# Two-layer modulated transformer backbone with four-branch mixers and gated FFN

A Trainium2 kernel in Tile, and a series of changes to it. Each change is traced through the code, then its result is given.

Each of two layers runs a mixer with four branches (grouped-query attention A and C, latent attention B, pooling D), an output projection with post-norm and residual, and a gated FFN whose 22 hidden blocks are handled in two halves of 11. Activations and weights are split into a high and a low part, and `gemm` adds three products of these parts in PSUM banks taken by `pg` and `pa`. TensorE multiplies and transposes, ScalarE and VectorE evacuate, split and normalise, GpSimd takes the power -1/2, and DMA queues load the weights. The modulation columns, except indices 0 and 1 of layer 0, which `ada_first` makes, come from the generator `ada_cols`, which `tick` advances while weights load and which is drained where its results are due. Tile orders every reader after its writer and hands a slot of a tag on only after the last access of the tile that holds it.

## The inputs

The reference program's inputs, by name, type and shape:

~~~text
x: float32 [1, 256, 1024]
c: float32 [1, 1024]
ctx: float32 [1, 256, 1024]
c_ctx: float32 [1024]
ada_w: float32 [2, 1024, 6144]
ada_b: float32 [2, 6144]
mix_pre_g: float32 [2, 1024]
mix_post_g: float32 [2, 1024]
ffn_pre_g: float32 [2, 1024]
ffn_post_g: float32 [2, 1024]
w_in: float32 [2, 1024, 5792]
a_qn_g: float32 [2, 64]
a_kn_g: float32 [2, 64]
b_qa_g: float32 [2, 256]
b_kva_g: float32 [2, 128]
b_w_qb: float32 [2, 256, 384]
b_w_kvb: float32 [2, 128, 512]
c_sink: float32 [2, 4]
d_w_pool: float32 [2, 4, 64, 64]
d_scale: float32 [2, 256]
w_branch: float32 [2, 4, 256, 1024]
w_out: float32 [2, 1024, 1024]
w_ffn1: float32 [2, 1024, 2816]
w_ffn3: float32 [2, 1024, 2816]
w_ffn2: float32 [2, 2816, 1024]
~~~

## The kernel

This version passes the check below. Parts that the changes do not touch are left out, as marked.

~~~python
from contextlib import ExitStack
import numpy as np
import concourse.bass as bass
import concourse.tile as tile
from concourse import mybir
F = mybir.dt.float32
R = mybir.dt.float32r
BF = mybir.dt.bfloat16
AF = mybir.ActivationFunctionType
ALU = mybir.AluOpType
AX = mybir.AxisListType
D = 1024
NK = 8
LAYERS = 2
D_FF = 2816
NF = D_FF // 128
C_QA, C_KA, C_QBA, C_KVBA, C_QC, C_KC, C_U, C_G = 0, 256, 512, 768, 928, 1184, 1440, 1696
EPS = 1e-6
WB = 8
RB = 4
TB = 2
HB = 3
ZT = 2
PN = 0
OF = 2
FB = 28
GB = 4
PB = 2
FZ = (0, 2, 0, 0, 1)
FILL = (2.0, 1.8)
RATE = (0.3, 0.45, 0.9, 1.0)
CUT = (3, 6)
XPOS = (1, 0)
PUMP = ((0, 20, 2.5, 2.5, 7.5, 15), (15, 0, 30, 20, 2.5, 0))
NEG = -1e30
def shape_tables():
    t = np.arange(256)
    row, col = (t // 64).astype(np.float32), (t % 64).astype(np.float32)
    def rope(rot):
        n = rot // 4
        inv = np.float32(10000.0) ** (-np.arange(n, dtype=np.float32) / np.float32(n))
        ang = np.concatenate([row[:, None] * inv, col[:, None] * inv], axis=-1).astype(np.float32)
        c, s = np.cos(ang).astype(np.float32), np.sin(ang).astype(np.float32)
        return np.concatenate([c, c, -s, s], axis=-1)
    def tok(a):
        return np.ascontiguousarray(a.reshape(2, 128, -1).transpose(1, 0, 2))
    r64, r32 = tok(rope(64)), tok(rope(32))
# ... lines 48 to 59 left out
class Backbone:
    def __init__(self, tc, ctx, d):
        self.tc, self.nc, self.d = tc, tc.nc, d
        p = lambda name, bufs=1, **k: ctx.enter_context(tc.tile_pool(name=name, bufs=bufs, **k))
# ... lines 64 to 71 left out
        self.H = [tuple(self.hp.tile([128, 512], R, tag=f"h{k}{x}", name="h") for x in "hl") for k in range(NK)]
        self.head = {}
    def act(self, out, in_, func=AF.Copy, **k):
        return self.nc.scalar.activation(out, in_, func, **k)
    def tt(self, out, a, b, op):
        return self.nc.vector.tensor_tensor(out=out, in0=a, in1=b, op=op)
    def ts(self, out, a, s1, s2=None, op0=ALU.mult, op1=ALU.add):
        if s2 is None:
            return self.nc.vector.tensor_scalar(out=out, in0=a, scalar1=s1, scalar2=None, op0=op0)
        return self.nc.vector.tensor_scalar(out=out, in0=a, scalar1=s1, scalar2=s2, op0=op0, op1=op1)
    def stt(self, out, a, s, b, op0, op1):
        return self.nc.vector.scalar_tensor_tensor(out=out, in0=a, scalar=s, in1=b, op0=op0, op1=op1)
    def split(self, h, l, src, scale=None):
        if scale is None:
            self.act(h, src)
            self.tt(l, src, h.bitcast(F), ALU.subtract)
        else:
            self.act(h, src, scale=scale)
            self.stt(l, src, scale, h.bitcast(F), ALU.mult, ALU.subtract)
    def sm(self, n, tag):
        return self.small.tile([128, n], F, tag=tag, name=tag)
    def pow_half(self, v, n, tag):
        r = self.sm(n, "r" + tag)
        self.nc.gpsimd.tensor_tensor(out=r, in0=v, in1=self.mhalf[:, 0:n], op=ALU.pow)
        return r
    def rstd(self, ss, n, n_el, tag):
        v = self.sm(n, "v" + tag)
        self.ts(v, ss, 1.0 / n_el, EPS)
        return self.pow_half(v, n, tag)
    def wpair(self):
        return tuple(self.wp.tile([128, 512], R, tag=x, name=x, bufs=WB) for x in ("wh", "wl"))
    def wload(self, src, nk, n, pair=None):
        raw = self.wp.tile([128, 1024], F, tag="raw", name="raw", bufs=RB)
        rv = raw[:, 0:nk * n].rearrange("p (k n) -> p k n", k=nk)
        self.nc.sync.dma_start(rv, src)
        out, step = [], 512 // n
        for k0 in range(0, nk, step):
            m = min(step, nk - k0)
            h, l = (pair or self.wpair)()
            self.split(h[:, 0:m * n], l[:, 0:m * n], rv[:, k0:k0 + m].rearrange("p k n -> p (k n)"))
            out += [(h[:, i * n:(i + 1) * n], l[:, i * n:(i + 1) * n]) for i in range(m)]
            self.tick()
        return out
    def tick(self):
        self.due += self.rate
        while self.due >= 1:
            self.due -= 1
            next(self.bg, None)
    def background(self, g, rate):
        self.bg, self.rate, self.due = g, rate, 0.0
    def wunit(self, w, c0, n, k0=0, nk=NK, pair=None):
        v = w.rearrange("(k p) n -> p k n", p=128)
        out = []
        step = 1024 // n
        for k in range(k0, k0 + nk, step):
            m = min(step, k0 + nk - k)
            out += self.wload(v[:, k:k + m, c0:c0 + n], m, n, pair)
        return out
    def gemm(self, jobs, nk):
        for k in range(nk):
            for ps, lhs, rhs, opens in jobs:
                (ah, al), (bh, bl) = lhs[k], rhs[k]
                mm, last = self.nc.tensor.matmul, k == nk - 1
                mm(ps, ah, bh, start=k == 0 and opens, stop=False, skip_group_check=True)
                mm(ps, ah, bl, start=False, stop=False, skip_group_check=True)
                mm(ps, al, bh, start=False, stop=last, skip_group_check=True)
    def gemm1(self, ps, lhs, rhs):
        self.gemm([(ps, lhs, rhs, True)], len(lhs))
    def tr(self, out, in_):
        k = in_.shape[0]
        self.nc.tensor.transpose(out, in_, self.ident[0:k, 0:k])
    def pg(self):
        return self.psg.tile([128, 512], F, tag="g", name="g")
    def pa(self):
        return self.psa.tile([128, 512], F, tag="a", name="a")
    def setup(self):
        nc, d, c = self.nc, self.d, self.const
        t = lambda shape, name, dt=F: c.tile(shape, dt, name=name, tag=name)
        self.ident = t([128, 128], "ident")
        cin = self.tp.tile([16, 128], F, tag="cin", name="cin")
# ... lines 152 to 155 left out
        ones = self.tp.tile([128, 128], F, tag="ones", name="ones")
# ... lines 157 to 169 left out
    def vectors(self, l):
        d, c, g = self.d, self.const, self.nc.sync.dma_start
        vin = self.tp.tile([85, 128], F, tag=f"vin{l}", name="vin")
# ... lines 173 to 181 left out
        col = c.tile([128, 85], F, tag=f"cols{l}", name="cols")
# ... lines 183 to 186 left out
    def tables(self):
        nc, d, c, g = self.nc, self.d, self.const, self.nc.sync.dma_start
        t = lambda shape, name, dt=F: c.tile(shape, dt, name=name, tag=name)
        self.r64, self.r32 = t([128, 2, 128], "r64"), t([128, 2, 64], "r32")
        g(self.r64, d["rope64"])
        g(self.r32, d["rope32"])
        mf = self.tp.tile([128, 2, 128], F, tag="mf", name="mf")
        g(mf, d["mask"])
        self.mask, self.identb = t([128, 2, 128], "mask", BF), t([128, 128], "identb", BF)
        nc.vector.tensor_copy(self.mask, mf)
        nc.vector.tensor_copy(self.identb, self.ident)
    def layer_consts(self, l):
        nc, d, c = self.nc, self.d, self.const
        t = lambda shape, name, dt=F: c.tile(shape, dt, name=name, tag=name)
        g = nc.gpsimd.dma_start
        gk = t([128, 2, 64], "gk")
        g(gk[:, 0], d["a_qn_g"][l].partition_broadcast(128))
        g(gk[:, 1], d["a_kn_g"][l].partition_broadcast(128))
        self.gk = gk
        self.rg = t([128, 2, 2, 128], "rg")
        for tt in range(2):
            self.tt(self.rg[:, tt, :, 0:64], gk, self.r64[:, tt:tt + 1, 0:64].to_broadcast([128, 2, 64]), ALU.mult)
            for a, b in ((0, 32), (32, 0)):
                self.tt(self.rg[:, tt, :, 64 + a:96 + a], gk[:, :, b:b + 32],
                        self.r64[:, tt:tt + 1, 64 + a:96 + a].to_broadcast([128, 2, 32]), ALU.mult)
        self.sink, self.nsink = t([128, 4], "sink"), t([128, 4], "nsink")
        g(self.sink, d["c_sink"][l].partition_broadcast(128))
        self.ts(self.nsink, self.sink, -1.0)
        wpl = t([128, 2, 128], "wpl")
        nc.vector.memset(wpl, 0.0)
        for i in range(4):
            o = 64 * (i % 2)
            g(wpl[o:o + 64, i // 2, o:o + 64], d["d_w_pool"][l, i])
        self.wpl = wpl
    def ada_first(self, load, vec):
        w = self.d["ada_w"][0].rearrange("(k p) n -> p k n", p=128)
        raw = {}
        for h in range(2):
            for k in range(0, NK, 2):
                for j in range(2):
                    t = self.tp.tile([128, 2, 512], F, tag="ada", name="ada", bufs=16)
# ... lines 228 to 233 left out
        for j in range(2):
            for s in range(2):
                self.mod[0, j, s] = self.const.tile([128, NK], F, tag=f"ada0{j}{s}", name="adac")
        def add(j, h, x, y):
            c = slice(4 * h, 4 * h + 4)
            for s in range(2):
                o = self.mod[0, j, s][:, c]
                self.tt(o, x[:, :, s], o if y is None else y[:, c], ALU.add)
        v = self.vsums()
        for h in range(2):
            cut = (CUT[h], 0)
            ps = [self.pg() for j in range(2)]
            acc = [self.ap_.tile([128, 512], F, tag="acc", name="acc", bufs=2) for s in range(2)]
# ... lines 247 to 260 left out
            for j in range(2):
                row = self.tp.tile([128, 512], F, tag="row", name="row", bufs=4)
# ... lines 263 to 268 left out
    def vsums(self):
        return self.small.tile([128, 2, 32], F, tag="vsum", name="vsum", bufs=2)
    def ada_step(self, acc, raw, s, k, first):
        if k == 0:
            first(acc, raw, self.cs[:, s, 0:1])
        else:
            self.stt(acc, raw, self.cs[:, s, k:k + 1], acc, ALU.mult, ALU.add)
    def quad_sums(self, v, acc, tr):
        self.nc.vector.transpose(tr, acc)
        self.nc.vector.reduce_sum(v, tr.rearrange("p (a b) -> p a b", b=32), axis=AX.X)
    def fold_quads(self, ps, v):
        n = v.shape[1] * v.shape[2] // 4
        for i in range(4):
            self.nc.tensor.matmul(ps[32 * i:32 * i + 32, 0:n], self.quads,
                                  v.rearrange("p s (k i) -> p i s k", i=4)[:, i], start=True, stop=True)
    def ada_cols(self, l, j, streams):
        out = {s: self.const.tile([128, NK], F, tag=f"ada{l}{j}{s}", name="adac") for s in streams}
        self.mod.update({(l, j, s): out[s] for s in streams})
        w = self.d["ada_w"][l].rearrange("(k p) n -> p k n", p=128)
        v = self.vsums()
        def load(h, k):
            raw = self.wp.tile([128, 1024], F, tag="raw", name="araw", bufs=RB)
            c = slice(j * D + h * 512, j * D + h * 512 + 512)
            self.nc.sync.dma_start(raw.rearrange("p (k n) -> p k n", k=2), w[:, k:k + 2, c])
            return raw
        pairs = [(h, k) for h in range(2) for k in range(0, NK, 2)][1:]
        ahead = load(0, 0)
        yield
        for h in range(2):
            acc = {s: self.ap_.tile([128, 512], F, tag="acc", name="acc", bufs=2) for s in streams}
            for k in range(NK):
                if k % 2 == 0:
                    raw = ahead
                x = raw[:, k % 2 * 512:k % 2 * 512 + 512]
                for s in streams:
                    self.ada_step(acc[s], x, s, k, lambda o, x, c: self.act(o, x, scale=c))
                if k % 2 and pairs:
                    ahead = load(*pairs.pop(0))
                if k < NK - 1:
                    yield
            for i, s in enumerate(streams):
                self.quad_sums(v[:, s, 16 * h:16 * h + 16], acc[s], raw[:, i * 512:i * 512 + 512])
            yield
        yield
        ps = self.pa()
        self.fold_quads(ps, v[:, streams[0]:streams[-1] + 1])
        for i, s in enumerate(streams):
            self.tt(out[s], ps[:, 8 * i:8 * i + 8], self.cols[l]["ada"][:, j * NK:j * NK + 8], ALU.add)
    def ab(self, l, which, s, cs=(slice(0, NK),)):
        o = {"mix": 0, "ffn": 3}[which]
        sc = self.mod[l, o + 1, s]
        for c in cs:
            self.stt(sc[:, c], sc[:, c], 1.0, self.cols[l][which][:, c], ALU.add, ALU.mult)
        return sc, self.mod[l, o, s]
    def gate_rows(self, l, which, streams, bank):
        out = {}
        j, post = {"mix": (2, "mixp"), "ffn": (5, "ffnp")}[which]
        for s in streams:
            g = out[s] = self.tp.tile([128, D], F, tag="G", name="G", bufs=2)
            col = self.mod[l, j, s]
            self.tt(col, col, self.cols[l][post], ALU.mult)
            parts = [self.small.tile([128, NK], dt, tag="gc" + n, name="gc" + n) for dt, n in ((R, "h"), (R, "l"))]
            self.split(parts[0], parts[1], col)
            for h in range(2):
                ps = bank()
                for i, p in enumerate(parts):
                    dg = self.wp.tile([128, 512], R, tag="wl" if i else "wh", name="dg", bufs=WB)
# ... lines 336 to 344 left out
    def normed(self, x, ss, out):
        v = self.sm(1, "vn")
        self.ts(v, ss[:, 0:1], ss[:, 1:2], EPS, ALU.add, ALU.add)
        r = self.pow_half(v, 1, "n")
        for h in range(2):
            c = slice(h * 512, h * 512 + 512)
            self.ts(out[:, c], x[:, c], r)
    def turn_in(self, t, x, pss, ks):
        for k in ks:
            if k not in pss:
                pss[k] = self.pa()
            for i in range(2):
                o = i * 256 + t * 128
                self.tr(pss[k][:, o:o + 128], x[:, (k + i) * 128:(k + i + 1) * 128])
    def modulated(self, s, pss, ab, h):
        a, b = ab
        c = slice(s * 256, s * 256 + 256)
        for k, ps in pss.items():
            for i in range(2):
                t = self.tp.tile([128, 256], F, tag="hm", name="hm", bufs=HB)
                src = ps[:, i * 256:(i + 1) * 256]
                sc, bi = a[:, k + i:k + i + 1], b[:, k + i:k + i + 1]
                if i:
                    self.ts(t, src, sc, bi)
                else:
                    self.act(t, src, AF.Identity, scale=sc, bias=bi)
                self.split(h[k + i][0][:, c], h[k + i][1][:, c], t)
    def squares(self, x, junk, tag="ssn"):
        ss = self.sm(2, tag)
        for h in range(2):
            c = slice(h * 512, h * 512 + 512)
            self.act(junk[:, c], x[:, c], AF.Square, scale=1 / 32, accum_out=ss[:, h:h + 1])
        return ss
    def postnorm(self, u, ssp, x, square=True):
        v = self.sm(1, "vp")
        self.ts(v, ssp[:, 0:1], ssp[:, 1:2], EPS, ALU.add, ALU.add)
        r = self.pow_half(v, 1, "p")
        ss = self.sm(2, "ssn")
        for h in range(2):
            c = slice(h * 512, h * 512 + 512)
            self.stt(x[:, c], u[:, c], r, x[:, c], ALU.mult, ALU.add)
            if square:
                self.act(u[:, c], x[:, c], AF.Square, scale=1 / 32, accum_out=ss[:, h:h + 1])
        return ss
    def cols_of(self, h, c):
        return [(a[:, c], b[:, c]) for a, b in h]
    def tok(self, s, t):
        return slice(s * 256 + t * 128, s * 256 + t * 128 + 128)
    def group(self):
        return self.qp.tile([128, 5, 512], R, tag="grp", name="grp", bufs=GB)
    def tok_gemm(self, h, w, n, order, nk):
        out = {}
        for grp in order:
            jobs = []
            for s in grp:
                ps = self.pg()
                for t in range(2):
                    out[s, t] = ps[:, 256 * t:256 * t + n]
                    jobs.append((out[s, t], self.cols_of(h, self.tok(s, t)), w, t == 0))
            self.gemm(jobs, nk)
        return out
    def wide_gemm(self, h, w, nk, tiles, bank):
        pss = {k: bank() for k in tiles}
        self.gemm([(ps, self.cols_of(h, self.tok(*k)), w, True) for k, ps in pss.items()], nk)
        return pss
    def last_gemm(self, h, w, nk, tiles, evac, chain, turn):
        for i, k in enumerate(tiles):
            ps = self.pg()
            self.gemm([(ps, self.cols_of(h, self.tok(*k)), w, True)], nk)
            evac(1, {k: ps})
            chain(k)
            if 0 < i < 3:
                turn(tiles[i - 1])
        return [lambda k=k: turn(k) for k in tiles[min(2, len(tiles) - 1):]]
    def z_unit(self, l, c0, n, hs, streams):
        w = self.wunit(self.d["w_in"][l], c0, n)
        return self.tok_gemm(hs, w, n, [streams], NK).items()
    def put_v(self, grps, s, t, ps):
        o = (2 * s + t) * 128
        for g, grp in enumerate(grps):
            v = grp[:, 4, o:o + 128]
            self.split(v[:, 0:64], v[:, 64:128], ps[:, g])
    def z_gqa(self, l, kind, cq, hs, qs):
        zq = {(s, t): self.qp.tile([128, 6, 64], F, tag="zq", name="zq", bufs=4) for s in (0, 1) for t in range(2)}
        for (s, t), ps in self.head.pop("q", None) or self.z_unit(l, cq, 256, hs, qs):
            self.act(zq[s, t][:, 0:4].rearrange("p a b -> p (a b)"), ps)
        yield FZ[3]
        grps = [self.group() for _ in range(2)]
        for g in grps:
            self.nc.gpsimd.memset(g[64:128, 3].bitcast(F), 0.0)
        for (s, t), ps in self.z_unit(l, cq + 256, 256, hs, (0, 1)):
            z = zq[s, t]
            self.act(z[:, 4:6].rearrange("p a b -> p (a b)"), ps[:, 0:128])
            self.put_v(grps, s, t, ps[:, 128:256].rearrange("p (g d) -> p g d", g=2))
            h0 = 0 if s in qs else 4
            zz = z[:, h0:6]
            n = 6 - h0
            if kind == "A":
                sq = self.qp.tile([128, 6, 64], F, tag="zt", name="zsq", bufs=ZT)
                self.tt(sq[:, 0:n], zz, zz, ALU.mult)
                ss = self.sm(8, "ssq")
                self.nc.vector.reduce_sum(ss[:, 0:n], sq[:, 0:n], axis=AX.X)
                r = self.rstd(ss[:, 0:n], n, 64, "q")
                self.tt(zz, zz, r.unsqueeze(2).to_broadcast([128, n, 64]), ALU.mult)
                if s == 1:
                    for a, b, j in ((h0, 4, 0), (4, 6, 1)):
                        if b > a:
                            self.tt(z[:, a:b], z[:, a:b], self.gk[:, j:j + 1].to_broadcast([128, b - a, 64]), ALU.mult)
            if s == 0:
                parts = ((0, 4, self.rg[:, t, 0:1]), (4, 6, self.rg[:, t, 1:2])) if kind == "A" else ((0, 6, self.r64[:, t:t + 1]),)
                self.rope(z, parts, 64)
            yield FZ[4]
        self.zq, self.grps = zq, grps
# ... lines 458 to 476 left out
    def rope(self, z, parts, n):
        h = n // 2
        t2 = self.qp.tile([128, 6, 64], F, tag="zt", name="zt", bufs=ZT)
        for a, b, tab in parts:
            w = b - a
            bc = lambda x, m: x.to_broadcast([128, w, m])
            self.tt(t2[:, a:b, 0:h], z[:, a:b, h:n], bc(tab[:, :, n:n + h], h), ALU.mult)
            self.tt(t2[:, a:b, h:n], z[:, a:b, 0:h], bc(tab[:, :, n + h:2 * n], h), ALU.mult)
            self.tt(z[:, a:b, 0:n], z[:, a:b, 0:n], bc(tab[:, :, 0:n], n), ALU.mult)
        a, b = parts[0][0], parts[-1][1]
        self.tt(z[:, a:b, 0:n], z[:, a:b, 0:n], t2[:, a:b, 0:n], ALU.add)
    def scores(self, kind, grp, a, qc, kc):
        if kind == "B":
            q = lambda i: grp[0:96, i, qc]
            k = lambda i: grp[0:96, 2 + i, kc]
            return [(q(0), k(0)), (q(0), k(1)), (q(1), k(0))]
        return [(grp[:, a, qc], grp[:, 2, kc]), (grp[:, a, qc], grp[:, 3, kc])]
    def soft(self, kind, grp, a, head, s, qt):
        nc = self.nc
        scale = 96 ** -0.5 if kind == "B" else 0.125
        kc = slice(256, 512) if s else slice(0, 512)
        nk = kc.stop - kc.start
        ps = self.pa()
        mms = self.scores(kind, grp, a, self.tok(s, qt), kc)
        masked = kind == "C" and s == 0
        for i, (x, y) in enumerate(mms):
            nc.tensor.matmul(ps[:, 0:nk], x, y, start=i == 0, stop=i == len(mms) - 1 and not masked)
        if masked:
            m0 = 128 - 128 * qt
            nc.tensor.matmul(ps[:, m0:m0 + 128], self.identb, self.mask[:, qt], start=False, stop=True)
        nm = self.sm(1, "nm")
        nc.vector.reduce_max(nm, ps[:, 0:nk], axis=AX.X)
        if kind == "C":
            self.ts(nm, nm, -scale, self.nsink[:, head:head + 1], ALU.mult, ALU.min)
        else:
            self.ts(nm, nm, -scale)
        p = self.qp.tile([128, 512], F, tag="p", name="p", bufs=PB)[:, 0:nk]
        sm = self.sm(1, "sume")
        self.act(p, ps[:, 0:nk], AF.Exp, scale=scale, bias=nm, accum_out=sm)
        if kind == "C":
            e = self.sm(1, "esink")
            self.act(e, self.sink[:, head:head + 1], AF.Exp, bias=nm)
            self.tt(sm, sm, e, ALU.add)
        ri = self.sm(1, "rinv")
        nc.vector.reciprocal(ri, sm)
        if (2 * head + qt) % 4 < PN:
            self.act(p, p, scale=ri)
        else:
            self.ts(p, p, ri)
        return p
    def attend(self, kind, heads, ot, streams):
# ... lines 528 to 530 left out
        def turn(u, p):
            i, s, qt = u
            nkt = p.shape[1] // 128
            if qt == 0:
                self.pt = [self.qp.tile([128, 4, 256], R, tag=n, name=n, bufs=2) for n in ("pth", "ptl")]
            ps = self.pa()
            for k in range(nkt):
                self.tr(ps[:, k * 128:(k + 1) * 128], p[:, k * 128:(k + 1) * 128])
            w = slice(qt * 128, qt * 128 + 128)
            self.split(self.pt[0][:, 0:nkt, w], self.pt[1][:, 0:nkt, w], ps[:, 0:nkt * 128].rearrange("p (k q) -> p k q", q=128))
            return self.pt
        def values(u, pt):
# ... lines 543 to 552 left out
            if e == 0:
                f[s] = self.qp.tile([128, 256], F, tag="of", name="of", bufs=OF)
# ... lines 555 to 577 left out
    def o_tiles(self):
        return [self.qp.tile([128, 2, 512], R, tag="o", name="o", bufs=4) for _ in range(2)]
    def z_mla(self, l, hs, qs):
# ... lines 581 to 586 left out
        raw = self.wp.tile([128, 1024], F, tag="raw", name="raw", bufs=RB)
# ... lines 588 to 594 left out
        raw = self.wp.tile([128, 1024], F, tag="raw", name="raw", bufs=RB)
# ... lines 596 to 601 left out
        kvl = self.qp.tile([128, 512], R, tag="kvl", name="kvl")
        qT = [(qT4[:, 0], qT4[:, 1]), (qT4[:, 2], qT4[:, 3]), (qT4[:, 4], kvl)]
        def latents(ps, s, t, parts):
            m = len(parts)
            ss = self.sm(2, "ssl")
            for i, (o, n, _, _) in enumerate(parts):
                sq = self.qp.tile([128, 256], F, tag="zt", name="lsq", bufs=ZT)
# ... lines 609 to 613 left out
            for i, (o, n, slot, gains) in enumerate(parts):
                y = self.qp.tile([128, 256], F, tag="of", name="zl", bufs=OF)
# ... lines 616 to 627 left out
        for (s, t), ps in pss.items():
            latents(ps, s, t, [(256, 128, 2, cols["kva"])] + ([(0, 256, 0, cols["qa"])] if s in qs else []))
            z = zr[s, t] = self.qp.tile([128, 5, 32], F, tag="zr", name="zr", bufs=4)
# ... lines 631 to 644 left out
        self.mla = wq, wk, lat, zr
    def qk_mla(self, pair, qs):
        wq, wk, lat, zr = self.mla
        grps = [self.group() for _ in range(2)]
# ... lines 649 to 663 left out
        for e in range(2):
            g = grps[e]
            self.split(g[64:96, 0, 0:n], g[64:96, 1, 0:n], pq[32 * e:32 * e + 32, 0:n])
            self.split(g[64:96, 2], g[64:96, 3], pk[0:32])
        vm = slice(256 + pair * 128, 256 + pair * 128 + 128)
        ps = self.pa()
        for s in (0, 1):
            for t in range(2):
                c = self.tok(s, t)
                self.gemm([(ps[:, c], [lat(2, c)], [(wk[0][:, vm], wk[1][:, vm])], s + t == 0)], 1)
                self.put_v(grps, s, t, ps[:, c].rearrange("p (g d) -> p g d", g=2))
        return [(grps[e], 0, 2 * pair + e) for e in range(2)]
    def z_pool(self, l, hs, streams):
        band = self.qp.tile([128, 5, 512], F, tag="grp", name="band", bufs=GB)
        bv = band.rearrange("p a b -> p (a b)")[:, 0:2048].rearrange("p (g t n) -> p g t n", g=4, t=2)
        self.nc.gpsimd.dma_start(bv, self.d["pool"])
        u = {}
        for (s, t), ps in self.head.pop("u", None) or self.tok_gemm(hs, self.first_w, 256, [streams], NK).items():
            u[s, t] = self.qp.tile([128, 256], F, tag="zq", name="u", bufs=4)
            self.act(u[s, t], ps)
        self.u = u, bv
    def pool(self, l, streams, ot):
        nc = self.nc
        u, bv = self.u
        for s in streams:
            c = slice(s * 256, s * 256 + 256)
            for pair in range(2):
                ps = self.pa()
                for e in range(2):
                    g = 2 * pair + e
                    for t in range(2):
                        nc.tensor.matmul(ps[64 * e:64 * e + 64, 0:256], u[s, t][:, g * 64:g * 64 + 64], bv[:, g, t],
                                         start=t == 0, stop=t == 1)
                pm = self.qp.tile([128, 256], F, tag="of", name="pm", bufs=OF)
                self.act(pm, ps[:, 0:256])
                ps = self.pa()
                nc.tensor.matmul(ps[:, 0:256], self.wpl[:, pair], pm, start=True, stop=True)
                self.split(ot[0][:, pair, c], ot[1][:, pair, c], ps[:, 0:256], scale=self.cols[l]["ds"][:, pair:pair + 1])
    def gates(self, l, b, hs, streams, ot, m, first, mT):
# ... lines 703 to 706 left out
        for cb in range(4):
# ... lines 708 to 712 left out
            for f in range(2):
                th.append(self.qp.tile([128, 512], F, tag="th", name="th", bufs=TB)[:, 0:n])
# ... lines 715 to 730 left out
    def mixer(self, l, xs, hs, streams):
        tc = self.tc
        with ExitStack() as st:
            self.qp = self.tp = st.enter_context(tc.tile_pool(name=f"mix{l}", bufs=1))
# ... lines 735 to 737 left out
            def fill():
                for j, (b, name) in enumerate(((3, "D"), (0, "A"), (1, "B"), (2, "C"))):
                    while name not in done:
                        yield None
                    if not m:
                        t = [self.mp.tile([128, D], F, tag="m", name="m", bufs=4) for _ in range(NK * n // D)]
                        m.extend(t[f * n // D][:, f * n % D:f * n % D + n] for f in range(NK))
                    if j == 3:
                        mT.extend(self.H)
                    yield from self.gates(l, b, hs, streams, ots[name], m, j == 0, mT if j == 3 else None)
                    spent.add(name)
            done, spent, gen, left = set(), set(), fill(), [0.0]
            def run(main):
                for t in main:
                    left[0] += t
                    while left[0] > 0:
                        c = next(gen)
                        if c is None:
                            break
                        left[0] -= c
            def o_tiles(after):
                while after not in spent:
                    left[0] -= next(gen)
                return self.o_tiles()
            def drain(g):
                for _ in g:
                    pass
            def heads(grps, hs_):
                return [(grps[h // 2], h % 2, h) for h in hs_]
            def pump(t):
                run([t])
            P = PUMP[l]
            for x in "DA":
                ots[x] = self.o_tiles()
            self.z_pool(l, hs, streams)
            run(self.z_gqa(l, "A", C_QA, hs, streams))
            self.pool(l, streams, ots["D"])
            done.add("D")
            pump(P[0])
            mla = self.z_mla(l, hs, streams)
            run([next(mla)])
            ga = self.qk_gqa(streams)
            pump(P[1])
            run(mla)
            pump(P[2])
            self.rate = RATE[1]
            run(self.attend("A", heads(ga, range(4)), ots["A"], streams))
            done.add("A")
            b0 = self.qk_mla(0, streams)
            pump(P[3])
            ots["B"] = o_tiles("D")
            run(self.attend("B", b0, ots["B"], streams))
            b1 = self.qk_mla(1, streams)
            run(self.z_gqa(l, "C", C_QC, hs, streams))
            pump(P[4])
            run(self.attend("B", b1, ots["B"], streams))
# ... lines 794 to 801 left out
        with ExitStack() as st:
            self.tp = st.enter_context(tc.tile_pool(name=f"out{l}", bufs=1))
# ... lines 804 to 807 left out
            ys = {k: self.tp.tile([128, D], F, tag="y", name="y", bufs=4) for k in tiles}
            ssp = {k: self.sm(2, "sspp") for k in tiles}
            tps = {s: {} for s in streams}
            def evac(cb, pss):
                c = slice(cb * 512, cb * 512 + 512)
                for k, ps in pss.items():
                    sq = self.tp.tile([128, 512], F, tag="sq2", name="sq2", bufs=2)
                    self.act(sq, ps, AF.Square, scale=1 / 32, accum_out=ssp[k][:, cb:cb + 1])
                    self.tt(ys[k][:, c], ps, g1[k[0]][:, c], ALU.mult)
            def chain(k):
                x = xs[k[0]][k[1]]
                self.normed(x, self.postnorm(ys[k], ssp[k], x), ys[k])
            def turn(k):
                s, t = k
                self.turn_in(t, ys[k], tps[s], range(0, NK, 2))
                if t == 1:
                    self.modulated(s, tps[s], ab2[s], self.H)
            pair = lambda: tuple(self.tp.tile([128, 512], R, tag="o" + x, name="o" + x, bufs=NK) for x in "hl")
            evac(0, self.wide_gemm(mT, self.wunit(self.d["w_out"][l], 0, 512), NK, tiles, self.pa))
            w = self.wunit(self.d["w_out"][l], 512, 512, pair=pair)
            drain(self.bg)
            ab2 = {s: self.ab(l, "ffn", s) for s in streams}
            if l == 0:
                for s in streams:
                    xs[s] = self.load_x(s)
            left = self.last_gemm(mT, w, NK, tiles, evac, chain, turn)
            self.ffn_head(l, streams, left)
    def ffn_head(self, l, streams, left):
        if len(streams) == 1:
            left.pop(0)()
            return
        us = [self.wunit(self.d[n][l], 0, 256) for n in ("w_ffn1", "w_ffn3")]
        pss = [[self.pg() for _ in range(2)] for _ in us]
        for s in streams:
            c = slice(s * 256, s * 256 + 256)
            for w, ps in zip(us, pss):
                self.gemm([(ps[f][:, c], self.cols_of(w, slice(f * 128, f * 128 + 128)), self.cols_of(self.H, c), s == 0)
                           for f in range(2)], NK)
                if left:
                    left.pop(0)()
        self.head["ffn"] = pss
    def mixer_head(self, l, streams, left):
        for x, c in (("u", C_U), ("q", C_QA)):
            self.head[x] = self.z_unit(l, c, 256, self.H, streams)
            if left:
                left.pop(0)()
    def load_x(self, s, queue=None):
        src = self.d["ctx" if s else "x"][0]
        out = []
        for t in range(2):
            x = self.mp.tile([128, D], F, tag="m", name="x", bufs=4)
            (queue or self.nc.gpsimd).dma_start(x, src[t * 128:(t + 1) * 128])
            out.append(x)
        return out
    def ffn(self, l, xs, streams, after, turn, then, square=True):
        tc = self.tc
        n = 256 * len(streams)
        w1, w3, w2 = self.d["w_ffn1"][l], self.d["w_ffn3"][l], self.d["w_ffn2"][l]
        st = ExitStack()
        fp = self.tp = st.enter_context(tc.tile_pool(name=f"ffn{l}", bufs=1))
        g2 = None
        tiles = [(s, t) for s in streams for t in range(2)]
        ys = {k: fp.tile([128, D], F, tag="y", name="y", bufs=4) for k in tiles}
        ssp = {k: self.sm(2, "sspp") for k in tiles}
        hn = self.cols_of(self.H, slice(0, n))
        fs = lambda w, f: [(x[:, f * 128:f * 128 + 128], y[:, f * 128:f * 128 + 128]) for x, y in w]
        pair = lambda: tuple(fp.tile([128, 512], R, tag="G2", name="g2", bufs=FB) for _ in range(2))
        head = self.head.pop("ffn", None)
        half = NF // 2
        for f0 in (0, half):
            G = []
            for fb in range(f0, f0 + half, 2):
                nf = min(2, f0 + half - fb)
                for j, w in enumerate((w1, w3)):
                    if fb == 0 and head:
                        ps = head[j]
                    else:
                        wu = self.wunit(w, fb * 128, nf * 128)
                        ps = [self.pg()[:, 0:n] for _ in range(nf)]
                        self.gemm([(ps[f], fs(wu, f), hn, True) for f in range(nf)], NK)
                    if w is w1:
                        ths = []
                        for f in range(nf):
                            th = fp.tile([128, 512], F, tag="th", name="th", bufs=TB)[:, 0:n]
                            self.act(th, ps[f], AF.Tanh, scale=0.5)
                            self.stt(th, th, 1.0, ps[f], ALU.add, ALU.mult)
                            ths.append(th)
                for f in range(nf):
                    self.stt(ths[f], ths[f], 0.5, ps[f], ALU.mult, ALU.mult)
                    gh, gl = (x[:, 0:n] for x in pair())
                    self.split(gh, gl, ths[f])
                    G.append((gh, gl))
                if g2 is None and f0:
                    g2 = self.gate_rows(l, "ffn", streams, self.pa)
            def evac(cb, pss):
                c = slice(cb * 512, cb * 512 + 512)
                for k, ps in pss.items():
                    y = ys[k][:, c]
                    if f0 == 0:
                        self.act(y, ps)
                    else:
                        self.tt(y, ps, y, ALU.add)
                        sq = fp.tile([128, 512], F, tag="sq2", name="sq2", bufs=2)
                        self.act(sq, y, AF.Square, scale=1 / 32, accum_out=ssp[k][:, cb:cb + 1])
                        self.tt(y, y, g2[k[0]][:, c], ALU.mult)
# ... lines 913 to 916 left out
        for _ in self.bg:
            pass
        def chain(k):
            after(k, ys[k], self.postnorm(ys[k], ssp[k], xs[k[0]][k[1]], square))
        then(self.last_gemm(G, w, half, tiles, evac, chain, lambda k: turn(k, ys[k])))
        st.close()
    def run(self):
        tc = self.tc
        self.mod = {}
        xs, both = {}, (0, 1)
        def ada_all(l, js, streams):
            for j in js:
                yield from self.ada_cols(l, j, streams)
        self.background(iter(()), 0)
        with tc.tile_pool(name="start", bufs=1) as self.tp:
            self.setup()
            self.cols = {}
            vec = [self.vectors(l) for l in range(LAYERS)]
            tmp = {s: [self.tp.tile([128, D], F, tag="xs", name="xs", bufs=4) for _ in range(2)] for s in both}
            first = self.ada_first(lambda: xs.update({s: self.load_x(s, self.nc.sync) for s in both}), vec[0])
            next(first)
            for s in both:
                for t in range(2):
                    self.normed(xs[s][t], self.squares(xs[s][t], tmp[s][t]), tmp[s][t])
            next(first)
            for h in range(2):
                for s in both:
                    ab = self.ab(0, "mix", s, (slice(4 * h, 4 * h + 4),))
                    pss = {}
                    for t in range(2):
                        self.turn_in(t, tmp[s][t], pss, (4 * h, 4 * h + 2))
                    self.modulated(s, pss, ab, self.H)
                if not h:
                    self.first_w = self.wunit(self.d["w_in"][0], C_U, 256)
            self.tables()
            self.layer_consts(0)
            for _ in vec[1]:
                pass
        self.background(ada_all(0, (2, 3, 4), both), RATE[0])
        self.mixer(0, xs, self.H, both)
        tps = {s: {} for s in both}
        def after(k, y, ss):
            self.normed(xs[k[0]][k[1]], ss, y)
        def turn(k, y):
            s, t = k
            self.turn_in(t, y, tps[s], range(0, NK, 2))
            if t == 1:
                self.modulated(s, tps[s], self.ab(1, "mix", s), self.H)
        def steps():
            yield from ada_all(0, (5,), both)
            yield from ada_all(1, (0, 1), both)
            yield from ada_all(1, (2, 3, 4), (0,))
        self.background(steps(), RATE[3])
        self.ffn(0, xs, both, after, turn, lambda left: self.mixer_head(1, (0,), left))
        self.layer_consts(1)
        self.mixer(1, xs, self.H, (0,))
        self.background(ada_all(1, (5,), (0,)), RATE[3])
        def store(k, y, ss):
            s, t = k
            for h in range(2):
                c = slice(h * 512, h * 512 + 512)
                self.nc.sync.dma_start(self.d["out"][0, t * 128:(t + 1) * 128, c], xs[s][t][:, c])
        self.ffn(1, xs, (0,), store, lambda k, y: None, lambda left: None, square=False)
_INS = ['x', 'c', 'ctx', 'c_ctx', 'ada_w', 'ada_b', 'mix_pre_g', 'mix_post_g', 'ffn_pre_g', 'ffn_post_g',
        'w_in', 'a_qn_g', 'a_kn_g', 'b_qa_g', 'b_kva_g', 'b_w_qb', 'b_w_kvb', 'c_sink', 'd_w_pool', 'd_scale',
        'w_branch', 'w_out', 'w_ffn1', 'w_ffn3', 'w_ffn2']
def build(shapes):
    import concourse.bacc as bacc
    nc = bacc.Bacc("TRN2", target_bir_lowering=False, num_devices=1)
    d = {n: nc.dram_tensor(f"in_{n}_dram", s, F, kind="ExternalInput").ap() for n, s in shapes.items()}
    d["out"] = nc.dram_tensor("out_0_dram", (1, 256, D), F, kind="ExternalOutput").ap()
    with tile.TileContext(nc) as tc, ExitStack() as ctx:
        Backbone(tc, ctx, d).run()
    return nc
def kernel(**inputs):
    from concourse.bass_utils import run_bass_kernel_spmd
    arrays = {n: np.ascontiguousarray(inputs[n]) for n in _INS}
    arrays.update(shape_tables())
    nc = build({n: a.shape for n, a in arrays.items()})
    r = run_bass_kernel_spmd(nc, [{f"in_{n}_dram": a for n, a in arrays.items()}], core_ids=[0])
    return r.results[0]["out_0_dram"]
~~~

## The check

Each version is built for the chip and then run in the instruction-level simulator with its race detector on. The run must end, and the outputs must be finite and agree with the reference within bounds. A version can fail by a data race (a PSUM bank conflict among them), a semaphore race, a deadlock, NaN or inf, wrong values, a read of memory that it has not written, or a refusal by the build. The simulator fills memory that was never written with NaN and refuses most reads of bytes that still belong to an earlier tile. Tile gives a tile its slot at its first write; tiles of one tag take their slots in the order in which the code first writes them, while other ready work may be reordered; a deadlock over slots is found when the kernel is built.

## Change 1, to the kernel above

~~~diff
--- before.py
+++ after.py
@@ -302,8 +302,6 @@
                 x = raw[:, k % 2 * 512:k % 2 * 512 + 512]
                 for s in streams:
                     self.ada_step(acc[s], x, s, k, lambda o, x, c: self.act(o, x, scale=c))
-                if k % 2 and pairs:
-                    ahead = load(*pairs.pop(0))
                 if k < NK - 1:
                     yield
             for i, s in enumerate(streams):
~~~

The change removes the statement in `ada_cols` that loads the next `ada_w` block into `ahead` after each odd `k`. Two things are to be checked: whether `raw` holds the rows and columns of the current `h` and `k` whenever `ada_step` reads it, and whether the transposes `quad_sums` writes into `raw` touch only bytes that no later step reads as weights.

`load(0, 0)` is now the only call of `load`; the seven entries of `pairs` are never taken. It fetches rows `k` 0 and 1 with the 512 columns of `h == 0`. `raw = ahead` runs at `k` 0, 2, 4 and 6 of both `h`, eight times, and binds that one tile each time. So for `h == 0` only `k` 0 and 1 meet their own rows. From `k == 2` on, `self.cs[:, s, k:k + 1]` scales the rows of `k` 0 or 1, and for `h == 1` the columns are wrong too.

After `k == 7` of `h == 0`, `quad_sums` writes the transposed sums into `raw[:, 0:512]`, and for a second stream into `raw[:, 512:1024]`. The next step, `h == 1` and `k == 0`, reads `raw[:, 0:512]` as weights. This is a second fault; the first is met earlier, at `h == 0` and `k == 2`.

Every byte read has been written and Tile orders the accesses, so nothing races or stalls. The `self.mod` columns made by `ada_cols` are wrong, and through `gate_rows` and `ab` the output gets wrong values.

Verdict: it gives wrong values.

Result: the version gave wrong values.

~~~text
output 0 (1, 256, 1024): relative error 1.908e+00 (under 2e-2 is asked for); farthest at (0, 51, 869): 73.2597427368164 for -18.482528686523438
~~~

## Change 2, to the kernel above

This one passes the check and is taken as given; a later change starts from it.

~~~diff
--- before.py
+++ after.py
@@ -28,7 +28,7 @@
 PB = 2
 FZ = (0, 2, 0, 0, 1)
 FILL = (2.0, 1.8)
-RATE = (0.3, 0.45, 0.9, 1.0)
+RATE = (0.1, 0.3, 0.9, 1.0)
 CUT = (3, 6)
 XPOS = (1, 0)
 PUMP = ((0, 20, 2.5, 2.5, 7.5, 15), (15, 0, 30, 20, 2.5, 0))
@@ -286,24 +286,16 @@
         self.mod.update({(l, j, s): out[s] for s in streams})
         w = self.d["ada_w"][l].rearrange("(k p) n -> p k n", p=128)
         v = self.vsums()
-        def load(h, k):
-            raw = self.wp.tile([128, 1024], F, tag="raw", name="araw", bufs=RB)
+        for h in range(2):
             c = slice(j * D + h * 512, j * D + h * 512 + 512)
-            self.nc.sync.dma_start(raw.rearrange("p (k n) -> p k n", k=2), w[:, k:k + 2, c])
-            return raw
-        pairs = [(h, k) for h in range(2) for k in range(0, NK, 2)][1:]
-        ahead = load(0, 0)
-        yield
-        for h in range(2):
             acc = {s: self.ap_.tile([128, 512], F, tag="acc", name="acc", bufs=2) for s in streams}
             for k in range(NK):
                 if k % 2 == 0:
-                    raw = ahead
+                    raw = self.wp.tile([128, 1024], F, tag="raw", name="araw", bufs=RB)
+                    self.nc.sync.dma_start(raw.rearrange("p (k n) -> p k n", k=2), w[:, k:k + 2, c])
                 x = raw[:, k % 2 * 512:k % 2 * 512 + 512]
                 for s in streams:
                     self.ada_step(acc[s], x, s, k, lambda o, x, c: self.act(o, x, scale=c))
-                if k % 2 and pairs:
-                    ahead = load(*pairs.pop(0))
                 if k < NK - 1:
                     yield
             for i, s in enumerate(streams):
@@ -430,8 +422,6 @@
             self.act(zq[s, t][:, 0:4].rearrange("p a b -> p (a b)"), ps)
         yield FZ[3]
         grps = [self.group() for _ in range(2)]
-        for g in grps:
-            self.nc.gpsimd.memset(g[64:128, 3].bitcast(F), 0.0)
         for (s, t), ps in self.z_unit(l, cq + 256, 256, hs, (0, 1)):
             z = zq[s, t]
             self.act(z[:, 4:6].rearrange("p a b -> p (a b)"), ps[:, 0:128])
@@ -490,7 +480,7 @@
             q = lambda i: grp[0:96, i, qc]
             k = lambda i: grp[0:96, 2 + i, kc]
             return [(q(0), k(0)), (q(0), k(1)), (q(1), k(0))]
-        return [(grp[:, a, qc], grp[:, 2, kc]), (grp[:, a, qc], grp[:, 3, kc])]
+        return [(grp[:, a, qc], grp[:, 2, kc]), (grp[0:64, a, qc], grp[0:64, 3, kc])]
     def soft(self, kind, grp, a, head, s, qt):
         nc = self.nc
         scale = 96 ** -0.5 if kind == "B" else 0.125
@@ -678,7 +668,8 @@
         bv = band.rearrange("p a b -> p (a b)")[:, 0:2048].rearrange("p (g t n) -> p g t n", g=4, t=2)
         self.nc.gpsimd.dma_start(bv, self.d["pool"])
         u = {}
-        for (s, t), ps in self.head.pop("u", None) or self.tok_gemm(hs, self.first_w, 256, [streams], NK).items():
+        w, self.first_w = self.first_w or self.wunit(self.d["w_in"][l], C_U, 256), None
+        for (s, t), ps in self.tok_gemm(hs, w, 256, [streams], NK).items():
             u[s, t] = self.qp.tile([128, 256], F, tag="zq", name="u", bufs=4)
             self.act(u[s, t], ps)
         self.u = u, bv
@@ -770,9 +761,12 @@
             for x in "DA":
                 ots[x] = self.o_tiles()
             self.z_pool(l, hs, streams)
-            run(self.z_gqa(l, "A", C_QA, hs, streams))
+            za = self.z_gqa(l, "A", C_QA, hs, streams)
+            if l:
+                next(za)
             self.pool(l, streams, ots["D"])
             done.add("D")
+            run(za)
             pump(P[0])
             mla = self.z_mla(l, hs, streams)
             run([next(mla)])
@@ -965,12 +959,11 @@
         def steps():
             yield from ada_all(0, (5,), both)
             yield from ada_all(1, (0, 1), both)
-            yield from ada_all(1, (2, 3, 4), (0,))
+            yield from ada_all(1, (2, 3, 4, 5), (0,))
         self.background(steps(), RATE[3])
         self.ffn(0, xs, both, after, turn, lambda left: self.mixer_head(1, (0,), left))
         self.layer_consts(1)
         self.mixer(1, xs, self.H, (0,))
-        self.background(ada_all(1, (5,), (0,)), RATE[3])
         def store(k, y, ss):
             s, t = k
             for h in range(2):
~~~

## Change 3, on top of change 2

~~~diff
--- before.py
+++ after.py
@@ -422,6 +422,8 @@
             self.act(zq[s, t][:, 0:4].rearrange("p a b -> p (a b)"), ps)
         yield FZ[3]
         grps = [self.group() for _ in range(2)]
+        for g in grps:
+            self.nc.gpsimd.memset(g[64:128, 3].bitcast(F), 0.0)
         for (s, t), ps in self.z_unit(l, cq + 256, 256, hs, (0, 1)):
             z = zq[s, t]
             self.act(z[:, 4:6].rearrange("p a b -> p (a b)"), ps[:, 0:128])
@@ -480,7 +482,7 @@
             q = lambda i: grp[0:96, i, qc]
             k = lambda i: grp[0:96, 2 + i, kc]
             return [(q(0), k(0)), (q(0), k(1)), (q(1), k(0))]
-        return [(grp[:, a, qc], grp[:, 2, kc]), (grp[0:64, a, qc], grp[0:64, 3, kc])]
+        return [(grp[:, a, qc], grp[:, 2, kc]), (grp[:, a, qc], grp[:, 3, kc])]
     def soft(self, kind, grp, a, head, s, qt):
         nc = self.nc
         scale = 96 ** -0.5 if kind == "B" else 0.125
@@ -668,8 +670,7 @@
         bv = band.rearrange("p a b -> p (a b)")[:, 0:2048].rearrange("p (g t n) -> p g t n", g=4, t=2)
         self.nc.gpsimd.dma_start(bv, self.d["pool"])
         u = {}
-        w, self.first_w = self.first_w or self.wunit(self.d["w_in"][l], C_U, 256), None
-        for (s, t), ps in self.tok_gemm(hs, w, 256, [streams], NK).items():
+        for (s, t), ps in self.head.pop("u", None) or self.tok_gemm(hs, self.first_w, 256, [streams], NK).items():
             u[s, t] = self.qp.tile([128, 256], F, tag="zq", name="u", bufs=4)
             self.act(u[s, t], ps)
         self.u = u, bv
~~~

The change restores the memset of `g[64:128, 3]`, the full-height second score matmul, and the use of `self.head["u"]` or `self.first_w` in `z_pool`. Two things are to be checked: whether every row of `grp[:, 3]` that the score matmul reads has been written, and whether the banks in `self.head["u"]` keep their sums until layer 1's `z_pool` copies them.

`self.nc.gpsimd.memset(g[64:128, 3].bitcast(F), 0.0)` writes rows 64 to 127 over all 512 columns of both groups, directly after `self.group()`. Rows 0 to 63 are those that the passing version it starts from reads as `grp[0:64, 3, kc]`. The other operand, `grp[:, a, qc]`, is already read at full height against `grp[:, 2, kc]`. So every row that the second matmul reads is written, Tile orders the memset before it, and the lower rows add products with 0.0. Kind B's score matmuls read only rows 0 to 95 of the groups from `qk_mla`.

In layer 0 `self.head` has no `"u"`, and `self.first_w` holds the `C_U` weights of layer 0. For layer 1, `mixer_head` calls `z_unit` with `C_U` and one stream: one `pg` bank, columns 0 to 255 for `t == 0` and 256 to 511 for `t == 1`. Only `t == 0` opens; per the Trainium skill's PSUM page this clears the written-bits of the whole bank, so `t == 1` overwrites first and then adds. `"q"` takes another bank. The last reader is `self.act(u[s, t], ps)`, and the slot is held until then.

Verdict: it passes the check.

Result: the version passed the check.

## Change 4, to the kernel above

~~~diff
--- before.py
+++ after.py
@@ -28,7 +28,7 @@
 PB = 2
 FZ = (0, 2, 0, 0, 1)
 FILL = (2.0, 1.8)
-RATE = (0.3, 0.45, 0.9, 1.0)
+RATE = (0.3, 0.45, 0.9, 1.0, 0.5)
 CUT = (3, 6)
 XPOS = (1, 0)
 PUMP = ((0, 20, 2.5, 2.5, 7.5, 15), (15, 0, 30, 20, 2.5, 0))
@@ -127,8 +127,10 @@
             m = min(step, k0 + nk - k)
             out += self.wload(v[:, k:k + m, c0:c0 + n], m, n, pair)
         return out
-    def gemm(self, jobs, nk):
+    def gemm(self, jobs, nk, at=None, then=None):
         for k in range(nk):
+            if k == at:
+                then()
             for ps, lhs, rhs, opens in jobs:
                 (ah, al), (bh, bl) = lhs[k], rhs[k]
                 mm, last = self.nc.tensor.matmul, k == nk - 1
@@ -356,13 +358,13 @@
             for i in range(2):
                 o = i * 256 + t * 128
                 self.tr(pss[k][:, o:o + 128], x[:, (k + i) * 128:(k + i + 1) * 128])
-    def modulated(self, s, pss, ab, h):
+    def modulated(self, s, pss, ab, h, tok=slice(0, 256)):
         a, b = ab
-        c = slice(s * 256, s * 256 + 256)
+        c = slice(s * 256 + tok.start, s * 256 + tok.stop)
         for k, ps in pss.items():
             for i in range(2):
-                t = self.tp.tile([128, 256], F, tag="hm", name="hm", bufs=HB)
-                src = ps[:, i * 256:(i + 1) * 256]
+                t = self.tp.tile([128, 256], F, tag="hm", name="hm", bufs=HB)[:, tok]
+                src = ps[:, i * 256 + tok.start:i * 256 + tok.stop]
                 sc, bi = a[:, k + i:k + i + 1], b[:, k + i:k + i + 1]
                 if i:
                     self.ts(t, src, sc, bi)
@@ -820,22 +822,48 @@
             def turn(k):
                 s, t = k
                 self.turn_in(t, ys[k], tps[s], range(0, NK, 2))
-                if t == 1:
+                if len(streams) == 1:
+                    self.modulated(s, tps[s], ab2[s], self.H, slice(t * 128, t * 128 + 128))
+                elif t == 1:
                     self.modulated(s, tps[s], ab2[s], self.H)
             pair = lambda: tuple(self.tp.tile([128, 512], R, tag="o" + x, name="o" + x, bufs=NK) for x in "hl")
-            evac(0, self.wide_gemm(mT, self.wunit(self.d["w_out"][l], 0, 512), NK, tiles, self.pa))
-            w = self.wunit(self.d["w_out"][l], 512, 512, pair=pair)
+            wo = self.d["w_out"][l]
+            if l == 0:
+                evac(0, self.wide_gemm(mT, self.wunit(wo, 0, 512), NK, tiles, self.pa))
+                w = self.wunit(wo, 512, 512, pair=pair)
+            else:
+                ws = [[], []]
+                for k in range(0, NK, 2):
+                    for cb in range(2):
+                        ws[cb] += self.wunit(wo, cb * 512, 512, k, 2, self.wpair if k < 4 else pair)
             drain(self.bg)
             ab2 = {s: self.ab(l, "ffn", s) for s in streams}
             if l == 0:
                 for s in streams:
                     xs[s] = self.load_x(s)
-            left = self.last_gemm(mT, w, NK, tiles, evac, chain, turn)
-            self.ffn_head(l, streams, left)
+                self.ffn_head(l, streams, self.last_gemm(mT, w, NK, tiles, evac, chain, turn))
+            else:
+                for t in range(2):
+                    pss = [self.pg() for _ in range(2)]
+                    lhs = self.cols_of(mT, self.tok(0, t))
+                    self.gemm([(pss[cb], lhs, ws[cb], True) for cb in range(2)], NK, 6 if t else None, lambda: turn((0, 0)))
+                    for cb in range(2):
+                        evac(cb, {(0, t): pss[cb]})
+                    chain((0, t))
+                self.tok_head(l, turn, pair)
+    def tok_head(self, l, turn, pair):
+        ws = [self.wunit(self.d["w_ffn1"][l], 0, 512), self.wunit(self.d["w_ffn3"][l], 0, 512, pair=pair)]
+        out = []
+        for t in range(2):
+            out.append([])
+            for w in ws:
+                ps = self.pg()
+                self.gemm1(ps, self.cols_of(self.H, self.tok(0, t)), w)
+                out[t].append(ps)
+            if t == 0:
+                turn((0, 1))
+        self.head["tok"] = out
     def ffn_head(self, l, streams, left):
-        if len(streams) == 1:
-            left.pop(0)()
-            return
         us = [self.wunit(self.d[n][l], 0, 256) for n in ("w_ffn1", "w_ffn3")]
         pss = [[self.pg() for _ in range(2)] for _ in us]
         for s in streams:
@@ -874,17 +902,37 @@
         pair = lambda: tuple(fp.tile([128, 512], R, tag="G2", name="g2", bufs=FB) for _ in range(2))
         head = self.head.pop("ffn", None)
         half = NF // 2
+        tok = []
+        for t, (a, b) in enumerate(self.head.pop("tok", ())):
+            th = fp.tile([128, 512], F, tag="tok", name="tok", bufs=2)
+            self.act(th, a, AF.Tanh, scale=0.5)
+            self.stt(th, th, 1.0, a, ALU.add, ALU.mult)
+            self.stt(th, th, 0.5, b, ALU.mult, ALU.mult)
+            tok.append(th)
+        def turn_tok():
+            gs = [[x.rearrange("p (f n) -> p f n", f=2) for x in pair()] for _ in range(2)]
+            for t, th in enumerate(tok):
+                ps = self.pa()
+                c = slice(t * 128, t * 128 + 128)
+                for f in range(4):
+                    self.tr(ps[:, f * 128:(f + 1) * 128], th[:, f * 128:(f + 1) * 128])
+                for i, (gh, gl) in enumerate(gs):
+                    self.split(gh[:, :, c], gl[:, :, c], ps[:, i * 256:i * 256 + 256].rearrange("p (f n) -> p f n", f=2))
+            return [(gh[:, f], gl[:, f]) for gh, gl in gs for f in range(2)]
         for f0 in (0, half):
             G = []
-            for fb in range(f0, f0 + half, 2):
+            for fb in range(4 if tok and not f0 else f0, f0 + half, 2):
                 nf = min(2, f0 + half - fb)
                 for j, w in enumerate((w1, w3)):
                     if fb == 0 and head:
                         ps = head[j]
                     else:
                         wu = self.wunit(w, fb * 128, nf * 128)
-                        ps = [self.pg()[:, 0:n] for _ in range(nf)]
+                        bank = self.pa if tok and fb == 4 and not j else self.pg
+                        ps = [bank()[:, 0:n] for _ in range(nf)]
                         self.gemm([(ps[f], fs(wu, f), hn, True) for f in range(nf)], NK)
+                    if tok and not f0 and not G:
+                        G += turn_tok()
                     if w is w1:
                         ths = []
                         for f in range(nf):
@@ -970,7 +1018,7 @@
         self.ffn(0, xs, both, after, turn, lambda left: self.mixer_head(1, (0,), left))
         self.layer_consts(1)
         self.mixer(1, xs, self.H, (0,))
-        self.background(ada_all(1, (5,), (0,)), RATE[3])
+        self.background(ada_all(1, (5,), (0,)), RATE[4])
         def store(k, y, ss):
             s, t = k
             for h in range(2):
~~~

For layer 1 the change works token tile by token tile, calls `turn((0, 0))` inside the second tile's `gemm`, and feeds 512 FFN columns through `turn_tok`. Two things are to be checked: whether `modulated` writes only columns of `self.H` that the running `gemm` no longer reads through `mT`, and whether `turn_tok` fills `G` once, in the order of the `w_ffn2` rows.

In the last branch `mT.extend(self.H)` makes `mT` the tiles of `self.H`. The `gemm` for `t == 0` reads columns 0 to 127, and the one for `t == 1` reads 128 to 255. At `k == 6` of the second, `turn((0, 0))` transposes `ys[(0, 0)]`, finished by `chain((0, 0))`, and `modulated` with `slice(0, 128)` writes columns 0 to 127. Their readers all stand earlier, and Tile holds the writes behind them. Columns 128 to 255 are written by `turn((0, 1))` in `tok_head`, after that `gemm` has been issued whole. So the running `gemm` loses nothing.

`if tok and not f0 and not G:` is true once: at `fb == 4` with `j == 0`. At `j == 1` `G` has four entries, and in the second half `f0` is 11. Bank columns `f * 128` hold block `f`; `split` puts blocks 0 and 1 into the first pair and 2 and 3 into the second, and the returned list keeps that order. `fb` 4, 6, 8 and 10 append 2, 2, 2 and 1 blocks, so `G` holds blocks 0 to 10 in row order. The second half appends 11 to 21.

Verdict: it passes the check.

Result: the version passed the check.

## Change 5, on top of change 4

~~~diff
--- before.py
+++ after.py
@@ -1013,12 +1013,11 @@
         def steps():
             yield from ada_all(0, (5,), both)
             yield from ada_all(1, (0, 1), both)
-            yield from ada_all(1, (2, 3, 4), (0,))
+            yield from ada_all(1, (2, 3, 4, 5), (0,))
         self.background(steps(), RATE[3])
         self.ffn(0, xs, both, after, turn, lambda left: self.mixer_head(1, (0,), left))
         self.layer_consts(1)
         self.mixer(1, xs, self.H, (0,))
-        self.background(ada_all(1, (5,), (0,)), RATE[4])
         def store(k, y, ss):
             s, t = k
             for h in range(2):
~~~

The change moves layer 1's `ada_cols` index 5 into the background steps of layer 0's `ffn` and removes the later background call. Two things are to be checked: whether `self.mod[1, 5, 0]` is completely written before layer 1's `gate_rows` reads it, and whether its `const` tile keeps that value unchanged through `mixer` of layer 1.

`steps()` now ends with `ada_all(1, (2, 3, 4, 5), (0,))`. In `ffn` of layer 0 the loop `for _ in self.bg:` runs that generator to its end before `last_gemm`. The last statement of `ada_cols`, `self.tt(out[s], ...)`, thereby writes all 8 columns of `self.mod[1, 5, 0]`. The reader, `self.gate_rows(l, "ffn", streams, self.pa)`, stands in the second half of layer 1's `ffn`, and Tile orders it behind that write. The tile is complete when it is read.

The tile comes from `self.const` under the tag `f"ada{l}{j}{s}"`, here `ada150`. No other combination of layer, index and stream forms that tag, so no other tile asks for its slot. In layer 1, `ab` touches indices 0, 1, 3 and 4, and the `"mix"` gate touches index 2; only the `"ffn"` gate touches index 5. After layer 0 the generator is exhausted: `next(self.bg, None)` returns `None` and `drain(self.bg)` does nothing, so `ada_cols` is not started again. The value stays unchanged through `mixer` and is scaled once in `gate_rows`.

Verdict: it passes the check.

Result: the version passed the check.

## Change 6, on top of change 4

~~~diff
--- before.py
+++ after.py
@@ -846,7 +846,7 @@
                 for t in range(2):
                     pss = [self.pg() for _ in range(2)]
                     lhs = self.cols_of(mT, self.tok(0, t))
-                    self.gemm([(pss[cb], lhs, ws[cb], True) for cb in range(2)], NK, 6 if t else None, lambda: turn((0, 0)))
+                    self.gemm([(pss[cb], lhs, ws[cb], True) for cb in range(2)], NK)
                     for cb in range(2):
                         evac(cb, {(0, t): pss[cb]})
                     chain((0, t))
~~~

The change removes the `at` and `then` arguments from the layer 1 output `gemm`, and with them the call `turn((0, 0))` made there. Two things are to be checked: whether columns 0 to 127 of `self.H` hold the modulated activations before the first `gemm1` in `tok_head`, and whether the `tps` banks that `modulated` reads have been written by `turn_in`.

`mT` is `self.H` after `mT.extend(self.H)`, so before the output projection columns 0 to 255 of `self.H` hold the transposed mixer result. Only `modulated`, called from `turn`, replaces them. The deleted argument made the only call `turn((0, 0))`; `tok_head` calls `turn((0, 1))` alone, after the `t == 0` products. Columns 0 to 127 are therefore never replaced. The first `gemm1` reads them through `self.tok(0, 0)`, and in `ffn` every block from `fb == 4` on reads them again through `hn`. What `chain((0, 0))` left in `ys[(0, 0)]` is read by nobody.

At `turn((0, 1))` the dictionary `tps[0]` is empty, so `turn_in` takes four `pa` banks and transposes into columns 128 to 255 and 384 to 511 of each. `modulated` with `slice(128, 256)` reads `i * 256 + 128` to `i * 256 + 256`, exactly those columns. This place holds: no unwritten bank column is read.

So the build and the run finish, but tokens 0 to 127 go through the FFN with mixer results in place of normalised, modulated activations. Their output rows are wrong.

Verdict: it gives wrong values.

Result: the version gave wrong values.

~~~text
output 0 (1, 256, 1024): relative error 5.114e-01 (under 2e-2 is asked for); farthest at (0, 29, 372): 14.935219764709473 for -28.248920440673828
~~~

## Change 7, on top of change 4

~~~diff
--- before.py
+++ after.py
@@ -904,7 +904,7 @@
         half = NF // 2
         tok = []
         for t, (a, b) in enumerate(self.head.pop("tok", ())):
-            th = fp.tile([128, 512], F, tag="tok", name="tok", bufs=2)
+            th = fp.tile([128, 512], F, tag="th", name="th", bufs=TB)
             self.act(th, a, AF.Tanh, scale=0.5)
             self.stt(th, th, 1.0, a, ALU.add, ALU.mult)
             self.stt(th, th, 0.5, b, ALU.mult, ALU.mult)
~~~

The change gives the two tiles kept in `tok` the tag `th` with `TB` slots in place of their own tag. Two things are to be checked: whether every read of these tiles by `turn_tok` precedes the first write of the next `th` tile, and whether `turn_tok` can obtain its `pa` banks while the sums of the `fb == 4` `gemm` are unread.

The two tiles in `tok` are the first of tag `th` in the pool of this `ffn`, and with `TB = 2` they hold both slots. Their only readers after the `self.stt` lines are the transposes in `turn_tok`. `if tok and not f0 and not G:` lets that call happen once, at `fb == 4` with `j == 0`, above the `th` lines of that block. The third `th` tile is first written by `self.act(th, ps[f], AF.Tanh, scale=0.5)`; Tile holds it until the transposes of a tile in `tok` are done. No read comes later.

Those transposes need one `pa` bank for each of two `t`, while the two sums of `fb == 4`, `j == 0` lie in `pa` banks too. `turn_in` keeps four `pa` banks open for keys 0, 2, 4 and 6, so the pool has at least four; the last `modulated` has released them. Two sums and two transposed tiles make four. The splits into `G2` need no `th` slot, 4 of `FB = 28` tiles being taken. So `turn_tok` finishes without waiting for the sums, and the `th` slots return.

Verdict: it passes the check.

Result: the version passed the check.

## Change 8, on top of change 4

~~~diff
--- before.py
+++ after.py
@@ -928,10 +928,9 @@
                         ps = head[j]
                     else:
                         wu = self.wunit(w, fb * 128, nf * 128)
-                        bank = self.pa if tok and fb == 4 and not j else self.pg
-                        ps = [bank()[:, 0:n] for _ in range(nf)]
+                        ps = [self.pg()[:, 0:n] for _ in range(nf)]
                         self.gemm([(ps[f], fs(wu, f), hn, True) for f in range(nf)], NK)
-                    if tok and not f0 and not G:
+                    if tok and not G:
                         G += turn_tok()
                     if w is w1:
                         ths = []
@@ -1018,7 +1017,7 @@
         self.ffn(0, xs, both, after, turn, lambda left: self.mixer_head(1, (0,), left))
         self.layer_consts(1)
         self.mixer(1, xs, self.H, (0,))
-        self.background(ada_all(1, (5,), (0,)), RATE[4])
+        self.background(ada_all(1, (5,), (0,)), RATE[3])
         def store(k, y, ss):
             s, t = k
             for h in range(2):
~~~

The change takes all `w_ffn1` and `w_ffn3` sums of `ffn` from `self.pg`, drops the `not f0` condition on `turn_tok`, and restores `RATE[3]` for the last background. Two things are to be checked: whether `G` in each half holds exactly the entries matching that half's `w_ffn2` rows, and whether the `pg` banks of `tok_head` are released before the `fb == 4` sums need them.

`G = []` runs for `f0 == 0` and again for `f0 == half`, which is 11. The guard is now `if tok and not G:`, and `tok` keeps its two tiles. In the first half the call at `fb == 4` gives blocks 0 to 3, and `fb` 4 to 10 append blocks 4 to 10: eleven entries. In the second half, at `fb == 11` with `j == 0`, `G` is empty, so blocks 0 to 3 are put in once more and blocks 11 to 21 follow: fifteen entries. `last_gemm(G, w, half, ...)` takes `k` 0 to 10. The rows of blocks 11 to 14 meet blocks 0 to 3, the rows of blocks 15 to 21 meet blocks 11 to 17, and blocks 18 to 21 are dropped.

`tok_head` leaves four `pg` banks, two for each `t`. The `tok` loop reads them by one `self.act` and two `self.stt` each, before any sum of `fb == 4`, and needs only the two slots of tag `tok`. The banks are released, so this place holds.

Nothing stalls, but the second half's product pairs the wrong blocks with its rows, and the output of layer 1 is wrong.

Verdict: it gives wrong values.

Result: the version gave wrong values.

~~~text
output 0 (1, 256, 1024): relative error 5.125e-01 (under 2e-2 is asked for); farthest at (0, 110, 98): 4.938812255859375 for -21.442533493041992
~~~
